# A change to a kernel

A Trainium2 kernel in raw Bass. Each change is traced through the code before it is run; then its result is given, and at the end why.

## The inputs

From the reference program:

~~~python
D_MODEL = 1024
BATCH = 1
SEQ = 1024
DEPTH = 2
DEC_BATCH = 8
DEC_SEQ = 8
PAST_LEN = 512
PAGE_SIZE = 128
N_MIXERS = 2
N_GDN = (DEPTH + 1) // 2
N_NSA = DEPTH // 2
GDN_HEADS = 8
GDN_DK = 128
GDN_DV = 128
GDN_CONV = 4
GDN_CHUNK = 64
GDN_QKV = GDN_HEADS * (2 * GDN_DK + GDN_DV)
GDN_IN = GDN_QKV + GDN_HEADS * GDN_DV + 2 * GDN_HEADS
NSA_HEADS = 16
NSA_KV_GROUPS = 2
NSA_HPG = NSA_HEADS // NSA_KV_GROUPS
NSA_DH = 64
NSA_KV_DIM = NSA_KV_GROUPS * NSA_DH
CMP_LEN = 32
CMP_STRIDE = 16
CMP_HID = 256
SEL_BLOCK = 64
SEL_TOP = 16
WINDOW = 512
Q_BLOCK = 128
NSA_IN = NSA_HEADS * NSA_DH + 6 * NSA_KV_DIM + 3 * NSA_HEADS
D_FF = ((-(-8 * D_MODEL // 3) + 255) // 256) * 256
RMS_EPS = 1e-6
L2_EPS = 1e-6
NEG_BIG = -1e30
kernel_name = 'hybrid_gdn_nsa_decoder_step'
~~~

The reference program's inputs, by name, type and shape:

~~~text
x_prompt: float32 [1, 1024, 1024]
x_sample: float32 [8, 8, 1024]
cache_nsa_kv: float32 [1, 40, 128, 4, 2, 64]
cache_nsa_win: float32 [1, 8, 512, 2, 2, 64]
state_gdn: float32 [1, 8, 8, 128, 128]
state_gdn_conv: float32 [1, 8, 3, 3072]
page_table: int32 [8, 4]
norm1_w: float32 [2, 1024]
norm2_w: float32 [2, 1024]
final_norm_w: float32 [1024]
gdn_w_in: float32 [1, 1024, 4112]
gdn_conv_w: float32 [1, 4, 3072]
gdn_A_log: float32 [1, 8]
gdn_dt_bias: float32 [1, 8]
gdn_norm_w: float32 [1, 128]
gdn_w_out: float32 [1, 1024, 1024]
nsa_w_in: float32 [1, 1024, 1840]
nsa_pe_k: float32 [1, 32, 64]
nsa_pe_v: float32 [1, 32, 64]
nsa_cmp_w1_k: float32 [1, 2048, 256]
nsa_cmp_w2_k: float32 [1, 256, 64]
nsa_cmp_w1_v: float32 [1, 2048, 256]
nsa_cmp_w2_v: float32 [1, 256, 64]
nsa_w_out: float32 [1, 1024, 1024]
ffn_w_in: float32 [2, 1024, 5632]
ffn_w_out: float32 [2, 2816, 1024]
~~~

## The kernel

This version passes the check below. Parts that the changes do not touch are left out, as marked.

~~~python
from contextlib import ExitStack
import numpy as np
import concourse.bass as bass
from concourse import mybir
F32 = mybir.dt.float32
I32 = mybir.dt.int32
ALU = mybir.AluOpType
ACT = mybir.ActivationFunctionType
AX = mybir.AxisListType
ds = bass.ds
P = 128
D = 1024
KD = D // P
TP = 1024
NB, TS = 8, 8
NS = NB * TS
NT = TP + NS
HG = 8
# ... lines 19 to 24 left out
DH = 64
NPG = 4
NPHYS = 40
NCMP = 63
# ... lines 29 to 32 left out
CONST = {}
def const_table():
    cols = []
    def add(name, a):
        a = np.asarray(a, np.float32)
        full = np.zeros((P, a.shape[1]), np.float32)
        full[:a.shape[0]] = a
        CONST[name] = (sum(c.shape[1] for c in cols), a.shape[1])
# ... lines 41 to 48 left out
    same = (i8 // TS) == (j8 // TS)
# ... lines 50 to 76 left out
def open_core(nc, ctx, io):
# ... lines 78 to 82 left out
    def sb(name, cols):
        return ctx.enter_context(nc.sbuf_tensor(name, [P, cols], F32))
    c.ct = sb("consts", NCONST)
    c.xT = sb("xT", KD * NT)[:, :].rearrange("p (k t) -> p k t", k=KD)
    c.xn = sb("xn", KD * NT)[:, :].rearrange("p (k t) -> p k t", k=KD)
    c.xTf = c.xT.rearrange("p k t -> p (k t)")
    c.xnf = c.xn.rearrange("p k t -> p (k t)")
    c.normw = sb("normw", P)[:, :]
    c.convw = sb("convw", 96)[:, :]
    c.W = 32900
# ... lines 93 to 98 left out
    c.ps = ctx.enter_context(nc.psum_tensor("ps", [P, 4096], F32))
# ... lines 100 to 103 left out
def const(c, name):
    o, w = CONST[name]
    return c.ct[:, o:o + w]
def take(c, cols):
    a = c.work[:, c.at:c.at + cols]
    c.at += cols
    assert c.at <= c.W, c.at
    return a
def bank(c, b, n=1):
    return c.ps[:, 512 * b:512 * (b + n)]
# ... lines 114 to 124 left out
def sems(nc, ctx, c, *names):
    c.n += 1
    new = [nc.alloc_semaphore(f"{n}_{c.n}") for n in names]
    c.open_sems += new
    return new
# ... lines 130 to 137 left out
    rows = take(c, 9 * D).rearrange("p (t d) -> p t d", t=9)
# ... lines 139 to 141 left out
        ld, ldc, tr, ev, zero, cpy = sems(nc, ctx, c, "loaded", "consts_loaded", "turned", "evacuated", "zeroed", "zero2")
# ... lines 143 to 157 left out
            def _(pool):
                pool.memset(vec[:, :], 0.0).then_inc(zero, 1)
# ... lines 160 to 164 left out
            def _(pe):
                pe.wait_ge(ldc, 16)
                pe.wait_ge(ld, 9 * 16)
                for n, (src, dst) in enumerate(jobs):
                    if n >= 8:
                        pe.wait_ge(ev, n - 7)
                    r = src.shape[0]
                    pe.transpose(bank(c, n % 8)[:, 0:r], src, const(c, "ident")[0:r, 0:r]).then_inc(tr, 1)
            @block.vector
            def _(dve):
                for n, (src, dst) in enumerate(jobs):
                    dve.wait_ge(tr, n + 1)
                    w = dst.shape[1]
                    dve.tensor_copy(dst, bank(c, n % 8)[:, 0:w]).then_inc(ev, 1)
# ... lines 179 to 185 left out
        acc = proj_psum(c, 0)
# ... lines 187 to 197 left out
            def _(pe):
                for k in range(KD):
                    pe.wait_ge(sqr, k + 1)
                    for n, ((o, w), a) in enumerate(zip(CH, acc)):
                        mm = pe.matmul(a, const(c, "ones"), sq[:, k % 2, o:o + w], start=(k == 0), stop=(k == KD - 1))
                    mm.then_inc(ss, 1)
            @block.vector
            def _(dve):
                dve.wait_ge(root, 3)
                dve.reciprocal(rt[:, :], rt[:, :]).then_inc(inv, 1)
                dve.wait_ge(inv, 1)
                for k in range(KD):
                    dve.scalar_tensor_tensor(out=out[:, k, :], in0=c.xT[:, k, :], scalar=c.normw[:, which * 8 + k:which * 8 + k + 1],
                                             in1=rt[:, :], op0=ALU.mult, op1=ALU.mult).then_inc(done, 1)
# ... lines 212 to 242 left out
def out_stage(c, nk, src, rhs, wbuf, wl, issued, p, after=None, back=None):
# ... lines 244 to 247 left out
        mm0, mm1, free0, free1, last, upd, sqd, added, summed, root, inv, done = sems(
            nc, ctx, c, "tile0_done", "tile1_done", "tile0_taken", "tile1_taken", "last_tile_chunk", "last_rows_updated", "rows_squared",
            "squares_added", "squares_summed", "rooted", "inverted", "normed")
# ... lines 251 to 330 left out
HK = KD // 2
HT = NT // 2
SUB = HT // 2
# ... lines 334 to 383 left out
        mixed, wmix, wstep, mm, av, dv, pv = sems(
            nc, ctx, c, "tokens_mixed", "weights_mixed", "weights_chain", "product_done", "scalar_done", "vector_done", "hidden_multiplied")
# ... lines 386 to 545 left out
    rows = take(c, 2 * P)
# ... lines 547 to 565 left out
            def _(pool):
                pool.memset(ba, 0.0).then_inc(z, 1)
                pool.memset(gs, 0.0).then_inc(z, 1)
                pool.memset(tot, 0.0).then_inc(z, 1)
# ... lines 570 to 638 left out
CONV_STEP = 2
# ... lines 640 to 655 left out
E_Q, E_K, E_V = [[(3 * j + m + 1) * UNIT for m in range(3)] for j in range(3)]
# ... lines 657 to 681 left out
        self.X, self.Y, self.Z = [512 * b for b in banks]
# ... lines 683 to 707 left out
    A, B, Dp, E0, E1, S = g0.X, g0.Y, g0.Z, g1.X, g1.Y, g1.Z
# ... lines 709 to 716 left out
    def ps(base, g, k, height=None, width=None):
        width = width or g.r
        return c.ps[0:(height or g.r), base + k * width:base + (k + 1) * width]
    def cols(a, g, height=None):
# ... lines 721 to 723 left out
    def psg(base, g, width=None):
# ... lines 725 to 736 left out
        (made, taken, hist, conv, sil, sqd, rooted, nconv, kq, vz, vt) = sems(
            nc, ctx, c, "unit_projected", "unit_taken", "history_set", "conv_done", "activated", "squared",
            "root_ready", "conv_rows_kept", "key_query_ready", "gate_ready", "values_ready")
        (p1, a1, egr, e2d, e2r, ltr, xrd, p2, zfree, scaled) = sems(
            nc, ctx, c, "turned_products", "tail_keys", "decays_from_start", "differences", "decays", "l_ready", "x_begun",
            "query_key", "scores_kept", "keys_scaled")
        pr, psr, yr, xr, mlr = [sems(nc, ctx, c, *[f"{n}_group{g}" for g in range(2)]) for n in
                                ("p_product", "p_copied", "y_products", "x_updated", "l_masked")]
# ... lines 745 to 750 left out
        (oc, osq, oss, ort, yd, dc, pc, first_step) = sems(
            nc, ctx, c, "o_copied", "o_squared", "o_summed", "o_rooted", "y_done", "vector_chain", "params_copied", "first_conv_chain")
# ... lines 753 to 847 left out
                            pe.transpose(ps(g.Z, g, k, width=P), blk(kT, g, k, P), const(c, "ident"))
# ... lines 849 to 851 left out
                            mm = pe.transpose(ps(g.X, g, k, width=P), blk(vT, g, k, P), const(c, "ident"))
# ... lines 853 to 920 left out
                    pe.transpose(ps(gs.Z, gs, 0, width=P), blk(kT, gs, 0, P), const(c, "ident"))
                    pe.transpose(ps(gs.Y, gs, 0, width=P), blk(vT, gs, 0, P), const(c, "ident")).then_inc(s1, 1)
# ... lines 923 to 1151 left out
                    def settle(ins):
                        n_chain[0] += 1
                        ins.then_inc(dc, 1)
                        dve.wait_ge(dc, i * CHAIN + n_chain[0])
# ... lines 1156 to 1177 left out
                        settle(dve.tensor_tensor(grp(xt, g), mask("ident", g), grp(xt, g), ALU.subtract))
# ... lines 1179 to 1217 left out
                            settle(dve.tensor_tensor(blk(xt, gs, 0), const(c, "ident")[0:NS, 0:NS], blk(xt, gs, 0), ALU.subtract))
# ... lines 1219 to 1342 left out
        back, tr, ev, st_, ow0, ow1 = sems(nc, ctx, c, "residual_back", "turned", "evacuated", "conv_stored", "out_w0_loaded", "out_w1_loaded")
        with nc.Block() as block:
            @block.sync
            def _(sp):
                sp.dma_start(wo[0], w_out[:, :, 0:P]).then_inc(ow0, 16)
                sp.dma_start(wo[1], w_out[:, :, P:2 * P]).then_inc(ow1, 16)
                sp.dma_start(c.xTf, park).then_inc(back, 16)
                sp.wait_ge(ev, 24)
                sp.dma_start(io["out8"][0, 0], conv_rows[0:3, :]).then_inc(st_, 16)
                sp.dma_start(io["out9"][0].rearrange("b r f -> (b r) f"), conv_rows[3:27, :]).then_inc(st_, 16)
            @block.tensor
            def _(pe):
                for n in range(24):
                    if n >= 8:
                        pe.wait_ge(ev, n - 7)
                    pe.transpose(bank(c, n % 8)[0:27, 0:P], c.newconv[:, n * 27:(n + 1) * 27], const(c, "ident")).then_inc(tr, 1)
            @block.vector
            def _(dve):
                for n in range(24):
                    dve.wait_ge(tr, n + 1)
                    dve.tensor_copy(conv_rows[0:27, n * P:(n + 1) * P], bank(c, n % 8)[0:27, 0:P]).then_inc(ev, 1)
# ... lines 1364 to 1370 left out
def final_stage(c, before):
    nc, io = c.nc, c.io
    c.at = 0
    rows = take(c, 9 * D).rearrange("p (t d) -> p t d", t=9)
    jobs = [(t, k) for t in range(9) for k in range(KD)]
    with ExitStack() as ctx:
        tr, ev, st_, normed, summed, root, inv = sems(nc, ctx, c, "turned", "evacuated", "rows_stored", "normed", "squares_summed", "rooted",
# ... lines 1378 to 1392 left out
            def _(dve):
                normalise(c, dve, before, 1, inv, 1, normed)
                dve.wait_ge(root, 1)
                normalise(c, dve, before, 2, inv, 2, normed)
            @block.scalar
            def _(act):
                act.wait_ge(summed, 1)
                root_of(c, act, before, 2, 6).then_inc(root, 1)
                for n, (t, k) in enumerate(jobs):
                    act.wait_ge(tr, n + 1)
                    r = P if t < 8 else NS
                    act.activation(rows[0:r, t, k * P:(k + 1) * P], bank(c, n % 8)[0:r, 0:P], ACT.Copy).then_inc(ev, 1)
# ... lines 1405 to 1418 left out
    a.qTf = take(c, HG * NT)
    a.qT = a.qTf.rearrange("p (k t) -> p k t", k=HG)
    a.kvT = take(c, 6 * NT).rearrange("p (k t) -> p k t", k=6)
    a.rows = take(c, 9 * 6 * P).rearrange("p (t f) -> p t f", t=9)
    a.gates = take(c, 9 * 48).rearrange("p (t f) -> p t f", t=9)
    a.kc = take(c, 320)
    a.vcp = take(c, P)
# ... lines 1426 to 1449 left out
def nsa_project(c, a, pre, before):
# ... lines 1451 to 1456 left out
    NQ, NK = HG // 2, 3
# ... lines 1458 to 1494 left out
            def _(act):
                act.wait_ge(summed, 1)
                root_of(c, act, before, 2, 6).then_inc(root, 1)
# ... lines 1498 to 1517 left out
    with ExitStack() as ctx:
        gm, gd, tr, ev, gst, vn, st = sems(nc, ctx, c, "gates_multiplied", "gates_done", "turned", "evacuated",
# ... lines 1520 to 1559 left out
            def _(act):
                act.wait_ge(gm, 1)
                act.activation(a.gates[:, 0:8, :], bank(c, 0)[:, 0:384].rearrange("p (t f) -> p t f", t=8), ACT.Sigmoid).then_inc(gd, 1)
                act.activation(a.gates[0:NS, 8, :], bank(c, 0)[0:NS, 384:432], ACT.Sigmoid).then_inc(gd, 1)
            @block.vector
            def _(dve):
                for n, (t, k) in enumerate(jobs):
                    dve.wait_ge(tr, n + 1)
                    r = P if t < 8 else NS
                    dve.tensor_copy(a.rows[0:r, t, k * P:(k + 1) * P], bank(c, 1 + n % 7)[0:r, 0:P]).then_inc(ev, 1)
def compress_stage(c, a):
# ... lines 1571 to 1573 left out
    NW = NPAIR // 8
# ... lines 1575 to 1580 left out
    bias = take(c, 4)
# ... lines 1582 to 1588 left out
    with ExitStack() as ctx:
        wl = sems(nc, ctx, c, *[f"w1_piece{q}_loaded" for q in range(PIECES)])
        pgl = sems(nc, ctx, c, *[f"pages{q}_loaded" for q in range(4)])
        pgs = sems(nc, ctx, c, *[f"pool_pages{q}_loaded" for q in range(4)])
        w2l, pel, tr, kept, pm, bc, hd, om, od = sems(
            nc, ctx, c, "w2_loaded", "positions_loaded", "turned", "pairs_kept", "piece_multiplied", "bias_copied",
            "hidden_done", "out_product", "out_copied")
        with nc.Block() as block:
            def fetch_pages(eng, kind, mine, landed):
                for q in range(4):
                    if kind:
                        eng.wait_ge(tr, 5 + 2 * q)
                    for n in mine:
                        hf, slot = n % 2, 4 * q + n // 2
                        page = eng.value_load(c.pages[0:1, q * 8 + n:q * 8 + n + 1], min_val=0, max_val=NPHYS - 1)
                        eng.dma_start(ring[hf * 64:hf * 64 + 64, slot], pool_d[ds(page, 1), kind].rearrange("o t q f -> (o t) q f")).then_inc(
# ... lines 1605 to 1621 left out
            def _(pool):
                fetch_pages(pool, 0, (0, 1), pgs)
                fetch_pages(pool, 1, (0, 1), pgs)
            @block.tensor
            def _(pe):
                def pairs(kind):
                    pe.wait_ge(pel, 32)
                    for n in range(JOBS):
                        if n >= 4:
                            pe.wait_ge(kept, kind * JOBS + n - 3)
                        b = bank(c, 4 + n % 4)
                        if n < 2:
                            for q in range(2):
                                mm = pe.matmul(b[q * DH:(q + 1) * DH, :], const(c, "ident")[:, n * DH:(n + 1) * DH], a.kvT[:, kind, q:TP:2],
                                               start=True, stop=True)
                        elif n == 2:
                            mm = pe.transpose(b[:, 0:LJ], pos[:, kind, :], const(c, "ident")[0:LJ, 0:LJ])
                        else:
# ... lines 1640 to 1642 left out
                            for s in range(4):
                                for par in range(2):
                                    mm = pe.matmul(b[par * DH:(par + 1) * DH, s * P:(s + 1) * P],
                                                   ring[:, 4 * q + s, par, g * DH:(g + 1) * DH], const(c, "ident"), start=True, stop=True)
                        mm.then_inc(tr, 1)
                def hidden(kind):
                    pe.wait_ge(kept, (kind + 1) * JOBS)
# ... lines 1650 to 1665 left out
                pe.wait_ge(kept, 2 * JOBS)
                for g in range(2):
                    for hf in range(2):
                        mm = pe.matmul(bank(c, 4)[g * DH:(g + 1) * DH, 0:NW], w2[:, 0, hf, :], hid[:, g * 2 + hf, :],
                                       start=(hf == 0), stop=(hf == 1))
                mm.then_inc(om, 1)
                hidden(1)
                pe.wait_ge(hd, 2)
                pe.wait_ge(od, 1)
# ... lines 1675 to 1682 stand in the diff
            def _(dve):
                def phases(g, first, n):
                    return xp[:, g, :, first // NPH:(first + n) // NPH].rearrange("p h m -> p m h")
                def keep_pairs(kind):
                    if kind:
                        dve.wait_ge(pm, PIECES)
                    for n in range(JOBS):
                        dve.wait_ge(tr, kind * JOBS + n + 1)
                        b = bank(c, 4 + n % 4)
                        if n < 2:
                            dve.tensor_copy(phases(n, 0, 512), b.rearrange("p (m h) -> p m h", h=NPH)).then_inc(kept, 1)
                        elif n == 2:
                            dve.tensor_copy(phases(0, NPAIR, LJ), b[:, 0:LJ].rearrange("p (m h) -> p m h", h=NPH))
                            dve.tensor_copy(phases(1, NPAIR, LJ), b[:, 0:LJ].rearrange("p (m h) -> p m h", h=NPH)).then_inc(kept, 1)
                        else:
                            q, g = (n - 3) // 2, (n - 3) % 2
                            dve.tensor_copy(phases(g, 512 * (q + 1), 512), b.rearrange("p (m h) -> p m h", h=NPH)).then_inc(kept, 1)
                def keep_bias(kind):
                    dve.wait_ge(pm, PIECES * (kind + 1))
                    if kind:
                        dve.wait_ge(hd, 1)
# ... lines 1704 to 1709 stand in the diff
                dve.wait_ge(om, 1)
# ... lines 1711 to 1717 stand in the diff
            @block.scalar
            def _(act):
                fetch_pages(act, 0, (2, 3, 4), pgl)
                fetch_pages(act, 1, (2, 3, 4), pgl)
                for kind in range(2):
                    act.wait_ge(bc, kind + 1)
                    if kind:
                        act.wait_ge(om, 1)
                    for n in range(4):
                        ins = act.activation(hid[:, n, :], bank(c, n)[:, 0:NW], ACT.Silu, bias=bias[:, n:n + 1])
                    ins.then_inc(hd, 1)
# ... lines 1729 to 1932 stand in the diff
    spare = a.rows.rearrange("p t f -> p (t f)")
    ring = [spare[:, n * 1024:(n + 1) * 1024].rearrange("p (n f) -> p n f", n=NPG) for n in range(6)]
    kv, wn = ring[0:3], ring[3:6]
    c.at = a.free
    kT = take(c, 2 * PAST)
    qb, knew, kcb, vcb, vnb = [[take(c, n) for _ in range(2)] for n in (NS, 2 * TS, 32, P, 2 * P)]
    pts = [take(c, 512) for _ in range(3)]
    small = [take(c, 12) for _ in range(2)]
    nmax, rsum, rc, coef = [[t[:, 3 * n:3 * n + 3] for t in small] for n in range(4)]
    ob = [take(c, P) for _ in range(2)]
    dead = a.kvT[:, 0:2, :].rearrange("p k t -> p (k t)")
    NPB = 2 * SK + NCMPS
    pb = [dead[:, n * NPB:(n + 1) * NPB] for n in range(2)]
# ... lines 1946 to 1952 left out
    with ExitStack() as ctx:
        kl = sems(nc, ctx, c, *[f"pages{n}_loaded" for n in range(3)])
        wl = sems(nc, ctx, c, *[f"window{n}_loaded" for n in range(3)])
        kt_, ktc, qc, sc, mk, mx, ex, cf, tr, ev, ev2, pv, cb, ot, od, vc = sems(
            nc, ctx, c, "keys_turned", "keys_copied", "inputs_copied", "scores_done", "masked", "maxima_ready", "probs_ready", "coefficients",
            "probs_turned", "turned_kept", "last_turned_kept", "outputs_done", "combined", "out_turned", "out_kept", "combine_chain")
        with nc.Block() as block:
            @block.gpsimd
            def _(pool):
                for b in range(NB):
                    if b >= 3:
                        pool.wait_ge(pv, b - 2)
                    for n in range(NPG):
                        page = pool.value_load(c.pages[0:1, b * NPG + n:b * NPG + n + 1], min_val=0, max_val=NPHYS - 1)
                        pool.dma_start(kv[b % 3][:, n, :], pool_d[ds(page, 1), :, 256:512].rearrange("o p f -> p (o f)")).then_inc(kl[b % 3], 16)
            @block.sync
            def _(sp):
                for b in range(NB):
                    if b >= 3:
                        sp.wait_ge(pv, b - 2)
                    sp.dma_start(wn[b % 3], win_d[b]).then_inc(wl[b % 3], 16)
            @block.tensor
            def _(pe):
# ... lines 1976 to 1985 left out
                def scores(b):
                    q, kn, kc = qb[b % 2], knew[b % 2], kcb[b % 2]
                    if b:
                        pe.wait_ge(ex, b)
                    pe.wait_ge(ktc, b + 1)
                    pe.wait_ge(qc, b + 1)
# ... lines 1992 to 2001 left out
                    mm.then_inc(sc, 1)
                def turn(b, x):
                    for m, (kind, n, col, w) in enumerate(GR[x]):
                        mm = pe.transpose(bank(c, 5 + x % 2)[0:w, m * P:(m + 1) * P], pb[b % 2][:, col:col + w], const(c, "ident"))
                    mm.then_inc(tr, 1)
                def products(b, x):
                    for m, (kind, n, col, w) in enumerate(GR[x]):
                        br = "csw".index(kind)
# ... lines 2010 to 2056 left out
            def _(dve):
# ... lines 2058 to 2067 left out
                def maxima(b):
                    dve.wait_ge(sc, b + 1)
                    for o, m in ((S0 + PAST, "s_new_add"), (WNEW, "s_new_add"), (W0, "s_far_add")):
                        dve.tensor_tensor(c.ps[:, o:o + TS], c.ps[:, o:o + TS], const(c, m), ALU.add).then_inc(mk, 1)
                    dve.wait_ge(mk, 3 * b + 3)
                    for br, (o, _, n) in enumerate(RANGE):
                        dve.tensor_reduce(nmax[b % 2][:, br:br + 1], c.ps[:, o:o + n], AX.X, ALU.max, negate=True).then_inc(mx, 1)
                def keep(b, x):
# ... lines 2076 to 2080 left out
                    while lo < len(ws):
# ... lines 2082 to 2084 left out
                        ins = dve.tensor_copy(pts[x][0:ws[lo], lo * P:hi * P], bank(c, 5 + x % 2)[0:ws[lo], lo * P:hi * P])
                        lo = hi
                    ins.then_inc(ev, 1)
                def coefficients(b):
                    n = b % 2
                    dve.wait_ge(ex, b + 1)
                    dve.reciprocal(rc[n], rsum[n]).then_inc(cf, 1)
                    dve.wait_ge(cf, 2 * b + 1)
                    dve.tensor_tensor(coef[n], rc[n], a.sgates[:, b * 3:b * 3 + 3], ALU.mult).then_inc(cf, 1)
                def combine(b):
                    n = b % 2
                    o = ob[n]
                    acc = bank(c, 7)
# ... lines 2098 to 2110 left out
                def keep_output(b):
                    dve.wait_ge(ot, b + 1)
                    xo = c.xn[:, :, b * TS + TP:b * TS + TP + TS]
                    dve.tensor_copy(xo[0:DH], bank(c, 6)[0:DH, 0:NS].rearrange("p (h t) -> p h t", h=HG))
                    dve.tensor_copy(xo[DH:P], bank(c, 6)[DH:P, NS:P].rearrange("p (h t) -> p h t", h=HG)).then_inc(od, 1)
# ... lines 2116 to 2130 left out
            def _(act):
# ... lines 2132 to 2136 left out
                def exps(b):
# ... lines 2138 to 2142 left out
                    for br, (o, d, w) in enumerate(RANGE):
                        ins = act.activation(pb[n][:, d:d + w], c.ps[:, o:o + w], ACT.Exp, bias=nmax[n][:, br:br + 1],
                                             accum_out=rsum[n][:, br:br + 1])
                    ins.then_inc(ex, 1)
                def keep_last(b):
# ... lines 2148 to 2150 left out
                    for m, (_, _, _, w) in enumerate(GR[2]):
                        ins = act.activation(pts[2][0:w, m * P:(m + 1) * P], bank(c, 5)[0:w, m * P:(m + 1) * P], ACT.Copy)
# ... lines 2153 to 2161 left out
def nsa_layer(c, pre, before):
# ... lines 2163 to 2171 left out
    def src(m, j):
# ... lines 2173 to 2215 left out
~~~

## The check

Each version is built for the chip and then run in the instruction-level simulator with its race detector on. The run must end, and the outputs must be finite and agree with the reference within bounds. A version can fail by a data race, a semaphore race, a deadlock, NaN or inf, wrong values, a read of memory that it has not written, or a refusal by the build. The simulator fills memory that was never written with NaN and refuses most reads of bytes that still belong to an earlier tile.

## Change 1, to the kernel above

~~~diff
--- before.py
+++ after.py
@@ -1675,8 +1675,9 @@
                 for n in range(9):
                     m, o = (NCMP, 0) if n == 0 else (NCMPS, 64 + 32 * (n - 1))
                     for g in range(2):
+                        r = slice(g * DH, g * DH + m) if n == 0 else slice(0, m)
                         for hf in range(2):
-                            mm = pe.matmul(bank(c, 4 + n // 4)[0:m, (n % 4) * P + g * DH:(n % 4) * P + (g + 1) * DH],
+                            mm = pe.matmul(bank(c, 4 + n // 4)[r, (n % 4) * P + g * DH:(n % 4) * P + (g + 1) * DH],
                                            hid[:, g * 2 + hf, o:o + m], w2[:, 1, hf, :], start=(hf == 0), stop=(hf == 1))
                 mm.then_inc(om, 1)
             @block.vector
@@ -1704,6 +1705,7 @@
                     for n in range(4):
                         ins = dve.tensor_copy(bias[:, n:n + 1], bank(c, n)[:, NW:NW + 1])
                     ins.then_inc(bc, 1)
+                dve.memset(a.vcp, 0.0)
                 keep_pairs(0)
                 keep_bias(0)
                 keep_pairs(1)
@@ -1711,7 +1713,8 @@
                 dve.tensor_copy(a.kc, bank(c, 4)[:, 0:NW]).then_inc(od, 1)
                 keep_bias(1)
                 dve.wait_ge(om, 2)
-                dve.tensor_copy(a.vcp[0:NCMP, :], bank(c, 4)[0:NCMP, 0:P])
+                for g in range(2):
+                    dve.tensor_copy(a.vcp[g * DH:g * DH + NCMP, g * DH:(g + 1) * DH], bank(c, 4)[g * DH:g * DH + NCMP, g * DH:(g + 1) * DH])
                 dve.tensor_copy(a.vcs[0:NCMPS, 0:3 * P], bank(c, 4)[0:NCMPS, P:4 * P])
                 dve.tensor_copy(a.vcs[0:NCMPS, 3 * P:7 * P], bank(c, 5)[0:NCMPS, :])
                 dve.tensor_copy(a.vcs[0:NCMPS, 7 * P:], bank(c, 6)[0:NCMPS, 0:P]).then_inc(od, 1)
@@ -1729,204 +1732,267 @@
 def prompt_attention(c, a):
     nc = c.nc
     c.at = a.free
-    qs = [a.kvT[:, n, 0:TP] for n in range(2)]
-    pr = [take(c, 1024 + 640 + 64) for _ in range(2)]
-    pts = [take(c, 512) for _ in range(2)]
-    ot = [take(c, P) for _ in range(2)]
-    nmax, rsum, rc, coef = take(c, 6), take(c, 6), take(c, 6), take(c, 6)
     QT = TP // P
-    UNITS = [(i, g) for i in range(QT) for g in range(2)]
-    NU = len(UNITS)
-    NHALF = 2 * NU
-    def blocks(k):
-        i, g = UNITS[k // 2]
-        w0 = max(0, i - 4)
-        if k % 2 == 0:
-            return [("s", n, 128 * n, P) for n in range(i + 1)]
-        return [("w", n, 1024 + 128 * (n - w0), P) for n in range(w0, i + 1)] + [("c", 0, 1664, NCMP)]
-    FLOW = []
-    for k in range(NHALF):
-        bl = blocks(k)
-        FLOW += [(k, bl[n:n + 4]) for n in range(0, len(bl), 4)]
-        if k % 4 == 1 and k > 4:
-            FLOW.append(((k - 5) // 4, None))
-    FLOW.append((QT - 1, None))
-    NF = len(FLOW)
-    taken = [x for x in range(NF) if FLOW[x][1]]
-    outs = [x for x in range(NF) if not FLOW[x][1]]
-    NT_, NO = len(taken), len(outs)
-    S, W = 0, 1024
+    steps = []
+    for t in range(HG):
+        steps.append((t, "c", None))
+        for i in range(QT):
+            steps += [(t, "s", i), (t, "w", i)]
+    NK = len(steps)
+    dead = a.kvT[:, 0:2, :].rearrange("p k t -> p (k t)")
+    pts = [dead[:, n * 512:(n + 1) * 512] for n in range(3)]
+    low = dead[:, 1536:1536 + 3 * P // 2].bitcast(mybir.dt.bfloat16)
+    ident_low, causal_low, far_low = [low[:, n * P:(n + 1) * P] for n in range(3)]
+    probs = {"s": [[take(c, TP) for g in range(2)] for _ in range(2)], "w": [[take(c, 5 * P) for g in range(2)] for _ in range(2)]}
+    pc = a.rows[:, 0:QT, 4 * P:5 * P]
+    pct = a.rows[:, 0:QT, 0:P]
+    small = take(c, 8 * 2 * 4 + 3 * 16)
+    nmax, rsum, rc, coef = [[small[:, 16 * n + 2 * m:16 * n + 2 * m + 2] for m in range(8)] for n in range(4)]
+    cmax, csum, ccoef = [small[:, 64 + 16 * n:64 + 16 * (n + 1)] for n in range(3)]
+    gates = a.gates.rearrange("p t f -> p (t f)")
+    def first_block(i):
+        return max(0, i - 4)
+    def count(k):
+        t, kind, i = steps[k]
+        return i + 1 if kind == "s" else i + 1 - first_block(i)
+    def buf(k, g):
+        return probs[steps[k][1]][steps[k][2] % 2][g]
+    def slot(k):
+        return 2 * (steps[k][2] % 2) + (steps[k][1] == "w")
+    def groups(k):
+        if steps[k][1] == "c":
+            return [[(i, None) for i in range(4 * x, 4 * x + 4)] for x in range(2)]
+        bl = [(n, g) for n in range(count(k)) for g in range(2)]
+        return [bl[x:x + 4] for x in range(0, len(bl), 4)]
+    TAKER = {0: "v", 1: "v", 2: "a", 3: "a"}
+    turns, kept_v, kept_a = {}, {}, {}
+    nt = nv = na = 0
+    for k in range(NK):
+        for x in range(len(groups(k))):
+            nt += 1
+            turns[k, x] = nt
+            if TAKER[x] == "v":
+                nv += 1
+                kept_v[k, x] = nv
+            else:
+                na += 1
+                kept_a[k, x] = na
     with ExitStack() as ctx:
-        qc, sc, mx, ex, tr, kept, okept, pv, cb, dc, mc = sems(
-            nc, ctx, c, "queries_copied", "scores_done", "maxima_ready", "probs_ready", "group_turned", "group_kept", "output_kept",
-            "unit_multiplied", "combined", "vector_chain", "masked")
+        low_ready, sc0, sc1, mx0, mx1, ex0, ex1, cst, cf, scaled, tr, kv, ka, unit, od = sems(
+            nc, ctx, c, "masks_ready", "scores0_done", "scores1_done", "maxima0_ready", "maxima1_ready", "probs0_ready", "probs1_ready",
+            "chain", "coefficients", "probs_scaled", "group_turned", "group_kept_vector", "group_kept_scalar", "unit_multiplied", "output_kept")
+        sc, mx, ex = (sc0, sc1), (mx0, mx1), (ex0, ex1)
         with nc.Block() as block:
             @block.tensor
             def _(pe):
-                def scores(t, k):
-                    i, g = UNITS[k // 2]
-                    q = qs[g][:, i * P:(i + 1) * P]
-                    w0, n = (max(0, i - 4), i + 1) if k % 2 else (0, i + 1)
-                    base, tile = (W, 4) if k % 2 else (S, 2)
-                    cols = (n - w0) * P
-                    for o in range(0, cols, 512):
-                        m = min(512, cols - o)
-                        mm = pe.matmul(c.ps[:, base + o:base + o + m], q, a.kvT[:, tile, w0 * P + o:w0 * P + o + m], start=True, stop=True)
-                    if k % 2:
-                        mm = pe.matmul(c.ps[:, W + 640:W + 640 + NCMP], q, a.kc[:, 0:NCMP], start=True, stop=True)
-                    mm.then_inc(sc, 1)
-                def products(t, x):
-                    k, gr = FLOW[x]
-                    if gr is None:
+                def scores(k):
+                    t, kind, i = steps[k]
+                    if kind == "c":
+                        if k:
+                            for g in range(2):
+                                pe.wait_ge(ex[g], k)
+                        pe.nop(nofuse=True)
+                        for i in range(QT):
+                            for g in range(2):
+                                r = slice(g * DH, (g + 1) * DH)
+                                mm = pe.matmul(c.ps[:, 1024 * g + i * NCMP:1024 * g + (i + 1) * NCMP],
+                                               a.qTf[r, t * NT + i * P:t * NT + (i + 1) * P], a.kc[r, 0:NCMP], start=True, stop=True)
+                                if i == QT - 1:
+                                    mm.then_inc(sc[g], 1)
                         return
-                    u, g = k // 2, UNITS[k // 2][1]
-                    o = c.ps[:, 3072 + 512 * (u % 2):3072 + 512 * (u % 2) + 384]
-                    pe.wait_ge(kept, t * NT_ + taken.index(x) + 1)
-                    for m, b in enumerate(gr):
-                        kind, kb, col, w = b
-                        same = [y for y in blocks(k) if y[0] == kind]
-                        br = "csw".index(kind)
-                        v = a.vcp[0:NCMP, :] if kind == "c" else a.rows[:, kb, 384:512] if kind == "s" else a.rows[:, kb, 640:768]
-                        mm = pe.matmul(o[:, br * P:(br + 1) * P], pts[x % 2][0:w, m * P:(m + 1) * P], v, start=(b == same[0]), stop=(b == same[-1]))
-                    if k % 2 and gr[-1][0] == "c":
-                        mm.then_inc(pv, 1)
-                with pe.Fori(0, HG) as t:
-                    pe.wait_ge(qc, t + 1)
-                    scores(t, 0)
-                    scores(t, 1)
-                    for x, (k, gr) in enumerate(FLOW):
-                        turned = c.ps[:, 2048 + 512 * (x % 2):2048 + 512 * (x % 2) + 512]
-                        if gr is None:
-                            if x == NF - 1:
-                                products(t, x - 1)
-                            pe.wait_ge(cb, t * NU + 2 * k + 2)
-                            pe.transpose(turned[:, 0:P], ot[k % 2], const(c, "ident")).then_inc(tr, 1)
-                            if x < NF - 1:
-                                products(t, x - 1)
+                    w0 = 0 if kind == "s" else first_block(i)
+                    n = count(k)
+                    for g in range(2):
+                        pe.wait_ge(ex[g], k)
+                        pe.matmul(c.ps[:, 1024 * g + (n - 1) * P:1024 * g + n * P], ident_low, causal_low, start=True, stop=False,
+                                  skip_group_check=True)
+                        if kind == "w" and i >= 4:
+                            pe.matmul(c.ps[:, 1024 * g:1024 * g + P], ident_low, far_low, start=True, stop=False, skip_group_check=True)
+                    pe.nop(nofuse=True)
+                    tile = 2 if kind == "s" else 4
+                    for o in range(0, n * P, 512):
+                        m = min(512, n * P - o)
+                        masked = o + m == n * P or (kind == "w" and i >= 4)
+                        for g in range(2):
+                            r = slice(g * DH, (g + 1) * DH)
+                            mm = pe.matmul(c.ps[:, 1024 * g + o:1024 * g + o + m], a.qTf[r, t * NT + i * P:t * NT + (i + 1) * P],
+                                           a.kvT[r, tile, w0 * P + o:w0 * P + o + m], start=not masked, stop=True, skip_group_check=True)
+                            if o + m == n * P:
+                                mm.then_inc(sc[g], 1)
+                def turn(k, x):
+                    t, kind, i = steps[k]
+                    if x == 0:
+                        pe.wait_ge(scaled, k + 1)
+                        pe.nop(nofuse=True)
+                    for m, (n, g) in enumerate(groups(k)[x]):
+                        if kind == "c":
+                            src = pc[:, n, :]
+                        else:
+                            src = buf(k, g)[:, n * P:(n + 1) * P]
+                        mm = pe.transpose(bank(c, 4 + x % 3)[:, m * P:(m + 1) * P], src, const(c, "ident"))
+                    mm.then_inc(tr, 1)
+                def group_ready(k, x):
+                    if TAKER[x] == "v":
+                        pe.wait_ge(kv, kept_v[k, x])
+                    else:
+                        pe.wait_ge(ka, kept_a[k, x])
+                def turns_of(k):
+                    t, kind, i = steps[k]
+                    for x in range(min(3, len(groups(k)))):
+                        turn(k, x)
+                    if kind == "w":
+                        if i == 0:
+                            for x in range(2):
+                                group_ready(k - 2, x)
+                        pe.matmul(bank(c, 7)[:, 0:P], a.vcp, pct[:, i, :], start=False, stop=False, skip_group_check=True)
+                def products(k, x):
+                    t, kind, i = steps[k]
+                    w0 = 0 if kind == "s" else first_block(i)
+                    col = 3 if kind == "s" else 5
+                    group_ready(k, x)
+                    pe.nop(nofuse=True)
+                    last = x == len(groups(k)) - 1
+                    for m, (n, g) in enumerate(groups(k)[x]):
+                        f = slice(g * DH, (g + 1) * DH)
+                        mm = pe.matmul(bank(c, 7)[f, 0:P], a.rows[:, w0 + n, col * P + g * DH:col * P + (g + 1) * DH],
+                                       pts[x % 3][:, m * P:(m + 1) * P], start=(kind == "s" and n == 0),
+                                       stop=(kind == "w" and n == count(k) - 1), skip_group_check=True)
+                    if last and kind == "w":
+                        mm.then_inc(unit, 1)
+                def products_of(k):
+                    t, kind, i = steps[k]
+                    if kind == "c":
+                        return
+                    if kind == "s" and k > 2:
+                        pe.wait_ge(od, t * QT + i)
+                    for x in range(min(3, len(groups(k)))):
+                        products(k, x)
+                    if len(groups(k)) > 3:
+                        pe.nop(nofuse=True)
+                        turn(k, 3)
+                        products(k, 3)
+                pe.wait_ge(low_ready, 1)
+                for k in range(NK + 3):
+                    if k < NK:
+                        scores(k)
+                    if 3 <= k:
+                        products_of(k - 3)
+                    if 2 <= k < NK + 2:
+                        turns_of(k - 2)
+            @block.vector
+            def _(dve):
+                chain = [0]
+                def settle(ins):
+                    chain[0] += 1
+                    ins.then_inc(cst, 1)
+                    dve.wait_ge(cst, chain[0])
+                def gates_of(t, i, br):
+                    o = t * 3 + i * 48 + br
+                    return gates[:, o:o + 25:24]
+                def maxima(k):
+                    t, kind, i = steps[k]
+                    for g in range(2):
+                        dve.wait_ge(sc[g], k + 1)
+                        if kind == "c":
+                            s = c.ps[:, 1024 * g:1024 * g + QT * NCMP]
+                            o, _ = CONST["cmp_add0"]
+                            settle(dve.tensor_tensor(s, s, c.ct[:, o:o + QT * NCMP], ALU.add))
+                            s3 = s.rearrange("p (i n) -> p i n", i=QT)
+                            m = cmax[:, g * QT:(g + 1) * QT]
+                            settle(dve.tensor_reduce(m, s3, AX.X, ALU.max, negate=True))
+                            dve.tensor_tensor(pc[:, :, g * DH:g * DH + NCMP], s3, m.rearrange("p (i o) -> p i o", o=1).to_broadcast([P, QT, NCMP]),
+                                              ALU.add).then_inc(mx[g], 1)
+                        else:
+                            dve.tensor_reduce(nmax[slot(k)][:, g:g + 1], c.ps[:, 1024 * g:1024 * g + count(k) * P], AX.X, ALU.max,
+                                              negate=True).then_inc(mx[g], 1)
+                def coefficients(k):
+                    t, kind, i = steps[k]
+                    for g in range(2):
+                        dve.wait_ge(ex[g], k + 1)
+                    if kind == "c":
+                        v = pc.rearrange("p i (g n) -> p g i n", g=2)[:, :, :, 0:NCMP]
+                        for g in range(2):
+                            ins = dve.tensor_reduce(csum[:, g * QT:(g + 1) * QT], v[:, g], AX.X, ALU.add)
+                        settle(ins)
+                        settle(dve.reciprocal(csum, csum))
+                        settle(dve.tensor_tensor(ccoef.rearrange("p (g i) -> p g i", g=2), csum.rearrange("p (g i) -> p g i", g=2),
+                                                 a.gates[:, 0:QT, t * 3:t * 3 + 25:24].rearrange("p i g -> p g i"), ALU.mult))
+                        dve.tensor_tensor(ccoef[:, 0:QT + 1:QT], ccoef[:, 0:QT + 1:QT], const(c, "row_has_cmp").to_broadcast([P, 2]),
+                                          ALU.mult).then_inc(cf, 1)
+                    else:
+                        settle(dve.reciprocal(rc[slot(k)], rsum[slot(k)]))
+                        dve.tensor_tensor(coef[slot(k)], rc[slot(k)], gates_of(t, i, 1 if kind == "s" else 2), ALU.mult).then_inc(cf, 1)
+                def keep(k):
+                    for x, gr in enumerate(groups(k)):
+                        if TAKER[x] != "v":
                             continue
-                        if gr[0] == blocks(k)[0]:
-                            pe.wait_ge(ex, t * NHALF + k + 1)
-                            if k + 2 < NHALF:
-                                scores(t, k + 2)
-                        if x >= 2 and FLOW[x - 2][1] is None:
-                            pe.wait_ge(okept, t * NO + outs.index(x - 2) + 1)
-                        if gr[0][0] == "c":
-                            pe.nop(nofuse=True)
-                        for m, (kind, kb, col, w) in enumerate(gr):
-                            mm = pe.transpose(turned[0:w, m * P:(m + 1) * P], pr[(k // 2) % 2][:, col:col + w], const(c, "ident"))
-                        mm.then_inc(tr, 1)
-                        if gr[0] == blocks(k)[0] and k % 2 == 0 and k >= 4:
-                            pe.wait_ge(cb, t * NU + k // 2 - 1)
-                        if x:
-                            products(t, x - 1)
+                        dve.wait_ge(tr, turns[k, x])
+                        n = len(gr) * P
+                        if steps[k][1] == "c":
+                            out = pct[:, 4 * x:4 * x + 4, :]
+                            ins = dve.tensor_copy(out, bank(c, 4 + x % 3).rearrange("p (i n) -> p i n", i=4))
+                        else:
+                            ins = dve.tensor_copy(pts[x % 3][:, 0:n], bank(c, 4 + x % 3)[:, 0:n])
+                        ins.then_inc(kv, 1)
+                dve.tensor_copy(ident_low, const(c, "ident"))
+                dve.tensor_copy(causal_low, const(c, "causal_add"))
+                dve.tensor_copy(far_low, const(c, "far_add"))
+                dve.memset(pc[:, :, :].rearrange("p i (g n) -> p i g n", g=2)[:, :, :, NCMP:DH], 0.0).then_inc(low_ready, 1)
+                for k in range(NK + 2):
+                    if k < NK:
+                        maxima(k)
+                    if 1 <= k <= NK:
+                        coefficients(k - 1)
+                    if 2 <= k:
+                        keep(k - 2)
             @block.scalar
             def _(act):
-                def exps(t, k):
-                    i, g = UNITS[k // 2]
-                    p = pr[(k // 2) % 2]
-                    o = 3 * ((k // 2) % 2)
-                    act.wait_ge(mx, t * NHALF + k + 1)
-                    if k % 2:
-                        n = i + 1 - max(0, i - 4)
-                        act.activation(p[:, 1664:1664 + NCMP], c.ps[:, W + 640:W + 640 + NCMP], ACT.Exp, bias=nmax[:, o:o + 1], accum_out=rsum[:, o:o + 1])
-                        act.activation(p[:, 1024:1024 + n * P], c.ps[:, W:W + n * P], ACT.Exp, bias=nmax[:, o + 2:o + 3],
-                                       accum_out=rsum[:, o + 2:o + 3]).then_inc(ex, 1)
+                def exps(k):
+                    t, kind, i = steps[k]
+                    for g in range(2):
+                        act.wait_ge(mx[g], k + 1)
+                        if kind == "c":
+                            v = pc[:, :, g * DH:g * DH + NCMP]
+                            act.activation(v, v, ACT.Exp).then_inc(ex[g], 1)
+                        else:
+                            n = count(k) * P
+                            act.activation(buf(k, g)[:, 0:n], c.ps[:, 1024 * g:1024 * g + n], ACT.Exp, bias=nmax[slot(k)][:, g:g + 1],
+                                           accum_out=rsum[slot(k)][:, g:g + 1]).then_inc(ex[g], 1)
+                def output(k):
+                    t, kind, i = steps[k]
+                    if kind == "w":
+                        act.wait_ge(unit, t * QT + i + 1)
+                        act.activation(c.xn[:, t, i * P:(i + 1) * P], bank(c, 7)[:, 0:P], ACT.Copy).then_inc(od, 1)
+                for k in range(NK + 3):
+                    if k < NK:
+                        exps(k)
+                    last_in = 3 <= k and len(groups(k - 3)) > 3 and steps[k - 3][1] != "c"
+                    if last_in:
+                        act.wait_ge(tr, turns[k - 3, 3])
+                        gr = groups(k - 3)[3]
+                        act.activation(pts[0][:, 0:len(gr) * P], bank(c, 4)[:, 0:len(gr) * P], ACT.Copy).then_inc(ka, 1)
+                    if 3 <= k:
+                        output(k - 3)
+                    if 2 <= k < NK + 2:
+                        for x, gr in enumerate(groups(k - 2)):
+                            if x == 2:
+                                act.wait_ge(tr, turns[k - 2, x])
+                                act.activation(pts[2][:, 0:len(gr) * P], bank(c, 6)[:, 0:len(gr) * P], ACT.Copy).then_inc(ka, 1)
+            @block.gpsimd
+            def _(pool):
+                for k in range(NK):
+                    t, kind, i = steps[k]
+                    pool.wait_ge(cf, k + 1)
+                    if kind == "c":
+                        for g in range(2):
+                            v = pc[:, :, g * DH:g * DH + NCMP]
+                            ins = pool.tensor_tensor(v, v, ccoef[:, g * QT:(g + 1) * QT].rearrange("p (i o) -> p i o", o=1).to_broadcast([P, QT, NCMP]),
+                                                     ALU.mult)
                     else:
-                        n = i + 1
-                        act.activation(p[:, 0:n * P], c.ps[:, S:S + n * P], ACT.Exp, bias=nmax[:, o + 1:o + 2], accum_out=rsum[:, o + 1:o + 2]).then_inc(ex, 1)
-                with act.Fori(0, HG) as t:
-                    exps(t, 0)
-                    exps(t, 1)
-                    for k in range(NHALF):
-                        for x in range(NF):
-                            if FLOW[x][1] is None or FLOW[x][0] != k:
-                                continue
-                            gr = FLOW[x][1]
-                            act.wait_ge(tr, t * NF + x + 1)
-                            src = c.ps[:, 2048 + 512 * (x % 2):2048 + 512 * (x % 2) + 512]
-                            full = len(gr) - (gr[-1][0] == "c")
-                            if full:
-                                ins = act.activation(pts[x % 2][:, 0:full * P], src[:, 0:full * P], ACT.Copy)
-                            if full < len(gr):
-                                cols = slice(full * P, (full + 1) * P)
-                                ins = act.activation(pts[x % 2][0:NCMP, cols], src[0:NCMP, cols], ACT.Copy)
-                            ins.then_inc(kept, 1)
-                        if k + 2 < NHALF:
-                            exps(t, k + 2)
-            @block.vector
-            def _(dve):
-                def maxima(t, k):
-                    i, g = UNITS[k // 2]
-                    o = 3 * ((k // 2) % 2)
-                    dve.wait_ge(sc, t * NHALF + k + 1)
-                    if k % 2:
-                        n = i + 1 - max(0, i - 4)
-                        d = c.ps[:, W + (n - 1) * P:W + n * P]
-                        dve.tensor_tensor(d, d, const(c, "causal_add"), ALU.add)
-                        if i >= 4:
-                            d = c.ps[:, W:W + P]
-                            dve.tensor_tensor(d, d, const(c, "far_add"), ALU.add)
-                        d = c.ps[:, W + 640:W + 640 + NCMP]
-                        dve.tensor_tensor(d, d, const(c, f"cmp_add{i}"), ALU.add).then_inc(mc, 1)
-                        dve.wait_ge(mc, t * NHALF + k + 1)
-                        dve.tensor_reduce(nmax[:, o:o + 1], d, AX.X, ALU.max, negate=True)
-                        dve.tensor_reduce(nmax[:, o + 2:o + 3], c.ps[:, W:W + n * P], AX.X, ALU.max, negate=True).then_inc(mx, 1)
-                    else:
-                        n = i + 1
-                        d = c.ps[:, S + i * P:S + n * P]
-                        dve.tensor_tensor(d, d, const(c, "causal_add"), ALU.add).then_inc(mc, 1)
-                        dve.wait_ge(mc, t * NHALF + k + 1)
-                        dve.tensor_reduce(nmax[:, o + 1:o + 2], c.ps[:, S:S + n * P], AX.X, ALU.max, negate=True).then_inc(mx, 1)
-                CHAIN = 4 * NU + 2
-                dve.memset(qs[0][DH:P, :], 0.0)
-                dve.memset(qs[1][0:DH, :], 0.0)
-                with dve.Fori(0, HG) as t:
-                    n_chain = [0]
-                    def settle(ins):
-                        n_chain[0] += 1
-                        ins.then_inc(dc, 1)
-                        dve.wait_ge(dc, t * CHAIN + n_chain[0])
-                    def coefficients(u):
-                        i, g = UNITS[u]
-                        o = 3 * (u % 2)
-                        dve.wait_ge(ex, t * NHALF + 2 * u + 2)
-                        settle(dve.reciprocal(rc[:, o:o + 3], rsum[:, o:o + 3]))
-                        ins = dve.tensor_tensor(coef[:, o:o + 3], rc[:, o:o + 3],
-                                                a.gates.rearrange("p t f -> p (t f)")[:, ds(t * 3 + (i * 48 + g * 24), 3)], ALU.mult)
-                        if u == 0 or u == 1:
-                            settle(ins)
-                            ins = dve.tensor_tensor(coef[:, o:o + 1], coef[:, o:o + 1], const(c, "row_has_cmp"), ALU.mult)
-                        settle(ins)
-                    def combine(u):
-                        i, g = UNITS[u]
-                        o = 3 * (u % 2)
-                        dve.wait_ge(pv, t * NU + u + 1)
-                        out = ot[i % 2][:, g * DH:(g + 1) * DH]
-                        acc = [c.ps[:, 3072 + 512 * (u % 2) + br * P + g * DH:3072 + 512 * (u % 2) + br * P + (g + 1) * DH] for br in range(3)]
-                        settle(dve.tensor_scalar(out, acc[0], coef[:, o:o + 1], None, ALU.mult))
-                        settle(dve.scalar_tensor_tensor(out=out, in0=acc[1], scalar=coef[:, o + 1:o + 2], in1=out, op0=ALU.mult, op1=ALU.add))
-                        dve.scalar_tensor_tensor(out=out, in0=acc[2], scalar=coef[:, o + 2:o + 3], in1=out,
-                                                 op0=ALU.mult, op1=ALU.add).then_inc(cb, 1)
-                    def keep_output(x):
-                        i = FLOW[x][0]
-                        dve.wait_ge(tr, t * NF + x + 1)
-                        dve.tensor_copy(c.xnf[:, ds(t * NT + i * P, P)], c.ps[:, 2048 + 512 * (x % 2):2048 + 512 * (x % 2) + P]).then_inc(okept, 1)
-                    dve.tensor_copy(qs[0][0:DH, :], a.qTf[0:DH, ds(t * NT, TP)])
-                    dve.tensor_copy(qs[1][DH:P, :], a.qTf[DH:P, ds(t * NT, TP)]).then_inc(qc, 1)
-                    maxima(t, 0)
-                    maxima(t, 1)
-                    for k in range(NHALF):
-                        if k + 2 < NHALF:
-                            maxima(t, k + 2)
-                        if k % 2:
-                            coefficients(k // 2)
-                        elif k >= 2:
-                            combine(k // 2 - 1)
-                        if k % 4 == 1 and k > 4:
-                            keep_output(outs[(k - 5) // 4])
-                    combine(NU - 1)
-                    keep_output(outs[-1])
-                    assert n_chain[0] == 4 * NU + 2, n_chain
+                        n = count(k) * P
+                        for g in range(2):
+                            ins = pool.tensor_scalar(buf(k, g)[:, 0:n], buf(k, g)[:, 0:n], coef[slot(k)][:, g:g + 1], None, ALU.mult)
+                    ins.then_inc(scaled, 1)
 def sample_attention(c, a):
     nc, io = c.nc, c.io
     SK = PAST + TS
~~~

### Trace

1. The hunks, in order.
 - compress, PE: for `n == 0`, group g now writes bank 4 rows `g*64 .. g*64+62`, columns `g*64 .. g*64+63`.
 - compress, DVE: `dve.memset(a.vcp, 0.0)` comes first, and two block-diagonal copies replace the single copy into `a.vcp`.
 - `prompt_attention`, state: it becomes a static list of steps, 17 per head (c, then s0, w0, ... s7, w7). Scores sit in banks 0-1 (g=0) and 2-3 (g=1), turned groups in banks 4-6, the accumulator in bank 7. `pts` and the bf16 masks lie in dead `kvT[:, 0:2]`; `pc` and `pct` lie in `a.rows`.
 - `prompt_attention`, engines: PE, DVE, ACT and Pool share 15 semaphores. Masks are added by matmul, and Pool scales the probabilities.

2. Compress. For g=1 the output is rows 64-126, M=63, starting at partition 64, a legal column tile. `start=(hf == 0)` clears the bits of bank 4 in quadrants 2-3 only; g=0 uses quadrants 0-1. Each pair of hf matmuls finishes before the next group starts, so a later clear loses no sum. The earlier use of bank 4 is copied to `a.kc` with `od`, and `pe.wait_ge(od, 1)` guards the reuse. The memset of `vcp` is followed by DVE increments of `kept`, which PE waits for before the `pm` and `om` increments that DVE waits on, so memset and copies are ordered. Rows 63 and 127 of `vcp` stay zero. This closes.

3. Space. New takes: 4*1024 + 4*640 + 112 = 6768 columns. The printed takes before `a.free` sum to 8704+6528+6912+432+320+128 = 23024; `vcs` needs 8*128 = 1024 more. That leads to 30816 of 32900. The remaining takes are left out, so the total cannot be completed, but about 2000 columns remain. The low masks end at column 1536+192 = 1728 of 2176.

4. Does masking by matmul accumulate properly? For w with i >= 4, n = 5: the causal matmul goes to columns 512-639 (bank 1 of the group), the far one to 0-127 (bank 0). Each has `start=True` in its own bank. The main matmul over 0-511 has `start=False`: it adds on the far columns and overwrites 128-511, whose bits were cleared. The Trainium skill's PSUM page gives exactly that rule. For s with n = 8, columns 0-511 use `start=True` and 512-1023 add onto 896-1023. The two row tiles (g) never share a bank. PE waits `low_ready` before the masks. The values of `causal_add` are left out.

5. Compressed scores: 8*63 = 504 columns, one bank per g. DVE adds the mask, takes the maximum with `settle`, and writes `pc`; ACT does the exponential in place. Pads at 63 and 127 are zeroed before `low_ready`. `cmp_add0` read at width 504 needs the eight tables to be adjacent; that line is left out.

6. Does the pipeline deadlock? In PE trip k: `scores(k)` waits ex >= k; `products_of(k-3)` waits copies from DVE and ACT trip k-1; `turns_of(k-2)` waits scaled >= k-1, from coefficients in DVE trip k-1. ACT trip k waits turn (k-3, 3) and `unit`, both issued in PE trip k, then turn (k-2, 2). ACT order (k-3,2), (k-3,3), (k-2,2) matches the `na` count; PE's turn order matches `turns`. The od wait for s at k=3 is 1, given by w0 (k=2). A middle trip, k=10 (step 7 = s3, 8 blocks, 2 groups), waits od >= 3, set in ACT trip 9. The last trip, 138, handles step 135 = w7. No cycle appears.

7. Bank 7: s0's products start both halves, the compressed matmul adds in `turns_of(w)` one trip after `products_of(s)` has begun... correction: in PE trip 4, `products_of(1)` (s0) comes before `turns_of(2)` (w0), so the start precedes the compressed addition, and w products follow in trip 5. `od` guards the next start. This closes.

8. Probability buffers. `exps(k)` overwrites the buffer of step k-4. It waits `mx`, which waits `sc` of `scores(k)`; PE issued every turn of step k-4 by trip k-1, before `scores(k)`. `pts[0]` for x=3 is written only after turn 3, which follows `products(k,0)`. Both close.

9. Are banks 4-6 free when a new turn writes them? For s and w steps, `turn(k,0)` runs in trip k+2 after `products_of(k-1)`, whose `group_ready(k-1, x)` waits prove the copies out of those banks are done. For a c step, however, `products_of` has:
 `if kind == "c": return`
 so no `group_ready` is met for it there. w0 waits for the c copies (`group_ready(k - 2, x)`), one step later.

10. First trips with numbers. Step 0 is c: PE trip 2 issues `turn(0,0)` into bank 4 and `turn(0,1)` into bank 5 (tr = 1, 2). In PE trip 3: `scores(3)` waits ex[g] >= 3; `products_of(0)` returns; `turns_of(1)` waits scaled >= 2 and transposes s0's two blocks into bank 4, columns 0-255. The reader of the old contents is DVE `keep(0)`, group 0: `dve.tensor_copy(out, bank(c, 4 + x % 3)...)`, all 512 columns of bank 4.

11. Does any wait order that copy before the transpose? DVE trip 2 runs `maxima(2)`, `coefficients(1)`, `keep(0)`, in that order.
 - scaled = 2 comes from Pool step 1, which waits cf >= 2, from `coefficients(1)`: before `keep(0)`.
 - ex >= 3 comes from `exps(2)`, which waits mx from `maxima(2)`: also before `keep(0)`.
 - `keep(0)` increments only `kv`, which PE first waits for in trip 4. DVE's next increments to `mx` belong to `maxima(3)`, which feeds ex = 4, not needed in trip 3.
 - ACT and Pool never wait on `kv`.
 So nothing orders DVE's read of bank 4 before PE's write. Besides the lost data, the PSUM page says that two engines in one bank and quadrant at once collide.

12. Could later steps hide it? The same pattern returns at every head (steps 17, 34, ...). In time, both the copy and Pool's scaling of s0 follow closely on `turn(0,0)`, so the copy may finish first, but only by speed. Bank 5 is safe: s0 has one group, and the next write to bank 5 comes after w0's predecessors have passed kv checks.

13. Ranking. The missing order on bank 4 between the compressed copy and s0's first transpose exists on every schedule and is met within the first head. The masks, counts and accumulation otherwise hold. The forecast is a data race in PSUM bank 4, with doubt only about whether the detector reports unordered accesses that do not overlap in time.

Verdict before the run: it fails with a data race (chance of passing: 20 in 100).

### Result

The version failed with a data race.

~~~text
PsumBankConflict: PSUM bank conflict (core 0): PE WRITE(ps) and the earlier DVE READ(ps) both use PSUM bank 4, partitions 0-31, and nothing orders them: the earlier instruction is DVE instruction #1526 and engine PE is only synchronized with DVE instructions through #1525.
Prior Instruction I-11800 : DVE TensorCopy wait:S[group_turned_29]>=1 out=[dt.float32@work_set+15232:[[32900, 128], [768, 4], [1, 128]]] in=[dt.float32@ps_set+2048:[[4096, 128], [1, 512]]]  update:S[group_kept_vector_29]++1
Current Instruction I-7355 :  PE Matmult out=[dt.float32@ps_set+2048:[[4096, 128], [1, 128]]] in=[dt.float32@consts_set:[[2516, 128], [1, 128]], dt.float32@work_set+26120:[[32900, 128], [1, 128]]] start_tensor_calc=True stop_tensor_calc=True is_transpose=True tile_size=(128, 128) tile_position=(0, 0) 
~~~

## Trying a fix

Steps 9 to 11 of the trace found this fault. In the message, the PE transpose into bank 4 is `turn(k, 0)` of an s0, and DVE #1526 is the compressed step's 512-column copy in `keep`; PE knows DVE only through #1525. The `kv` waits at w0 must move before s0's first turn.

~~~diff
--- before.py
+++ after.py
@@ -1839,10 +1839,10 @@
                 def turns_of(k):
                     t, kind, i = steps[k]
+                    if kind == "s" and i == 0:
+                        for x in range(2):
+                            group_ready(k - 1, x)
                     for x in range(min(3, len(groups(k)))):
                         turn(k, x)
                     if kind == "w":
-                        if i == 0:
-                            for x in range(2):
-                                group_ready(k - 2, x)
                         pe.matmul(bank(c, 7)[:, 0:P], a.vcp, pct[:, i, :], start=False, stop=False, skip_group_check=True)
                 def products(k, x):
~~~

Before each s0 transpose PE now waits for both compressed copies, so banks 4 and 5 are free, and program order carries the same proof to w0's use of `pct`. No deadlock appears: in the first head `keep(0)` runs in DVE trip 2 on turns from PE trip 2, while the wait stands in PE trip 3. No count or space changes. The left-out constants and a second, hidden fault are the remaining doubts. Chance of passing: 83 in 100.

The patched version passed the check.

The pass confirms that the missing order was the fault; the patched version was not run on a chip. The patch cures it. The compressed step's second copy reads bank 5, which s0 does not write, so s0's turn needs only the first of the two waits. In "must move", only the order is needed: w0's waits could have stayed as redundant ones.

## Why change 1 failed

The rule is the PSUM page's: accesses by two engines to one bank and quadrant need a semaphore between them. Before the change, `products` waited for `kept`, the turns waited for `okept` after an output group, and `qc` ordered a head's last output copy before the next head's turns, so every copy was ordered before its bank was written again.

A chip could be harmed too: the PSUM page gives `PSUM_COLLISION` and wrong reads when the two overlap, and a late copy would read s0's turned probabilities as `pct`.

The trace in hindsight. Steps 9 to 11 decided it. Step 3 is false in "about 2000 columns remain": the message's `work_set+26120` is s0's buffer, the first take at `a.free`, so the end is 26120 + 6768 = 32888 of 32900, and 12 remain. That step rested on left-out takes. The result settles step 13's doubt: the detector reports unordered accesses as such. Steps 4 and 5 left the mask values and `cmp_add0` adjacency to lines not printed; the patched version's pass speaks for them in the simulator only. Two details of the trace are off without changing its verdict: in step 6 the copy of a fourth group (k-3, 3) is made in ACT trip k, not k-1, and in step 8 the buffer overwritten is that of step k-5, not k-4, for s0, w0, s1 and w1 of every later head. The trace named no second fault, and the run showed none.

To carry over. When a software pipeline reuses PSUM banks and one kind of step returns early from the stage that waits for the copies, check that some wait still separates that step's copies from the next write to the same bank, whichever step makes it.
